# A change to a kernel

A Trainium2 kernel in Tile. Each change is traced through the code before it is run; then its result is given, and at the end why.

## The inputs

From the reference program:

~~~python
D_MODEL = 2048
BATCH = 1
SEQ = 256
DEPTH = 2
CTX_LEN = 256
GRID_W = 64
D_MIX = D_MODEL
HEAD_DIM = 128
ATTN_W = D_MIX // 2
N_HEADS = ATTN_W // HEAD_DIM
N_KV_HEADS = 2
GQA_GROUP = N_HEADS // N_KV_HEADS
KV_W = N_KV_HEADS * HEAD_DIM
POOL_W = D_MIX // 4
POOL_WINDOWS = (2, 4, 8, 16)
POOL_GROUPS = len(POOL_WINDOWS)
POOL_GC = POOL_W // POOL_GROUPS
FOURIER_W = D_MIX - ATTN_W - POOL_W
FOURIER_GROUPS = 4
FOURIER_GC = FOURIER_W // FOURIER_GROUPS
OFF_Q = 0
OFF_K = OFF_Q + ATTN_W
OFF_V = OFF_K + KV_W
OFF_POOL = OFF_V + KV_W
OFF_FOURIER = OFF_POOL + POOL_W
OFF_GATE = OFF_FOURIER + FOURIER_W
IN_W = OFF_GATE + D_MIX
Q_BLOCK = 128
ROPE_THETA = 10000.0
AXIS_ROT = HEAD_DIM // 2
EPS = 1e-6
CHUNK = 64
N_EVEN = (DEPTH + 1) // 2
N_ODD = DEPTH // 2
ROPE_THETA_2 = 500000.0
NORM_EPS = 1e-5
A_HEADS = 8
A_HEAD_DIM = 128
A_ROPE_DIM = A_HEAD_DIM // 4
A_NOPE_DIM = A_HEAD_DIM - A_ROPE_DIM
A_V_DIM = 128
A_WIDTH = A_HEADS * A_V_DIM
A_Q_RANK = 512
A_KV_RANK = 256
def setup_inputs(seed=0):
    out = dict(first_inputs(seed))
    for name, value in second_inputs(seed + 1).items():
        if name != "x":
            out[name + "_2"] = value
    return out
def setup_inputs(seed=0):
    import zlib
    import numpy as np
    out = dict(_drawn_inputs(seed))
    spreads = {}
    factors = {'ctx': 2.764,
     'ada_b': 3.637,
     'norm_g': 4.535,
     'q_norm_g': 8.0,
     'k_norm_g': 8.0,
     'pool_scale': 6.022,
     'norm_xattn_2': 8.0,
     'norm_mem_2': 8.0,
     'final_norm_2': 8.079,
     'dsa_cq_norm_2': 3.866,
     'dsa_ckv_norm_2': 8.0,
     'dsa_kidx_norm_2': 3.577,
     'rwkv_w2_2': 3.572,
     'rwkv_a0_2': 3.548,
     'rwkv_k_k_2': 8.0,
     'rwkv_k_a_2': 6.28,
     'rwkv_ln_w_2': 6.966,
     'rwkv_ln_b_2': 7.308,
     's5_lam_re_2': 64.0,
     's5_lam_im_2': 22.056,
     's5_log_dt_2': 25.08,
     's5_b_re_2': 30.808,
     's5_b_im_2': 31.312,
     's5_c_re_2': 30.896,
     's5_c_im_2': 30.944,
     's5_b_glu_2': 39.678,
     'norm_ffn_2': 4.637}
    for name, (base, spread) in spreads.items():
        noise = np.random.default_rng([zlib.crc32(name.encode()), seed]).standard_normal(out[name].shape)
        drawn = base * np.exp(spread * noise) if base else spread * noise
        out[name] = jnp.asarray(drawn.astype(out[name].dtype))
    for name, factor in factors.items():
        out[name] = (out[name] * factor).astype(out[name].dtype)
    return out
~~~

## The kernel

This version passes the check below. Parts that the changes do not touch are left out, as marked.

~~~python
from collections import deque
from contextlib import ExitStack, contextmanager
from itertools import chain
from types import SimpleNamespace
import numpy as np
import concourse.bass as bass
import concourse.tile as tile
from concourse import mybir
F32 = mybir.dt.float32
F32R = mybir.dt.float32r
I32 = mybir.dt.int32
AF = mybir.ActivationFunctionType
# ... lines 13 to 16 left out
T = 256
D = 2048
KT = D // 128
# ... lines 20 to 23 left out
KB = 2
# ... lines 25 to 29 left out
HQ, K0, K1 = 3, 2, 4
# ... lines 31 to 157 left out
class Prog:
    def __init__(self, tc, a, o):
        self.tc, self.nc, self.a, self.o = tc, tc.nc, a, o
        self.bg = deque()
        self.credit = 0.0
        self.sub = 0.0
# ... lines 164 to 169 left out
    def pool(self, name, bufs=1, **kw):
# ... lines 171 to 177 left out
    def tick(self, n=1.0):
        self.credit += n
        while self.bg and self.credit >= 1:
            self.credit -= 1
            try:
                with self.tc.high_priority(offset=-self.bgp):
                    next(self.bg[0])
            except StopIteration:
                self.bg.popleft()
        if not self.bg:
            self.credit = 0.0
    def run(self, gen, rate=0.0):
        for _ in gen:
            self.tick(rate)
# ... lines 192 to 196 left out
    def step(self, gen, n, rate=0.0):
        for _ in range(n):
# ... lines 199 to 202 left out
    def col(self, key):
        o, n = _CO[key]
        return self.cols[:, o:o + n]
# ... lines 206 to 223 left out
    def acc(self, shape=(512,)):
        return self.ps.tile([128] + list(shape), F32, name="acc", bufs=4)
    def sm(self, shape=(512,)):
        return self.ps.tile([128] + list(shape), F32, name="sm", bufs=4)
    def held(self, op):
        if self.hold:
            self.tc.keep_in_program_order(op)
    def split(self, hi, lo, src):
# ... lines 232 to 249 stand in the diff
        t = p.tile([128, 2, KB, 512], F32R, name="w_first", tag=tag)
        w = p.tile([128, KB, 512], F32, name="w_raw")
        self.nc.sync.dma_start(w, W[r0:r0 + KB * 128, c0:c0 + 512].rearrange("(k p) c -> p k c", p=128))
        self.split(t[:, 0], t[:, 1], w)
        return t[:, 0], t[:, 1]
    def mm_t(self, accs, per, wh, wl, kk, cw, mt, xh, xl, start, stop):
        nc = self.nc
        nj = (cw + mt - 1) // mt
        for j in range(nj):
            m = min(mt, cw - mt * j)
            A = accs[j // per][:m, j % per]
            first, last = j % per == 0, (j % per == per - 1 or j == nj - 1)
            h, lo = wh[:, kk, mt * j:mt * j + m], wl[:, kk, mt * j:mt * j + m]
            nc.tensor.matmul(A, h, xh, start=(start and first), stop=False)
            nc.tensor.matmul(A, h, xl, start=False, stop=False)
            nc.tensor.matmul(A, lo, xh, start=False, stop=(stop and last))
    def mm_n(self, A, wh, wl, kk, cw, xh, xl, start, stop):
        nc = self.nc
        nc.tensor.matmul(A, xh, wh[:, kk, :cw], start=start, stop=False)
        nc.tensor.matmul(A, xl, wh[:, kk, :cw], start=False, stop=False)
        nc.tensor.matmul(A, xh, wl[:, kk, :cw], start=False, stop=stop)
    def dense_t(self, W, r0, nk, c0, ncols, X, ntok, evac, mt=128, cstep=512):
        per = 512 // ntok
        for cb in range(0, ncols, cstep):
            cw = min(cstep, ncols - cb)
            nj = (cw + mt - 1) // mt
            accs = [self.acc((per, ntok)) for _ in range((nj + per - 1) // per)]
            for k0 in range(0, nk, KB):
                n = min(KB, nk - k0)
# ... lines 279 to 286 stand in the diff
                    yield
            for b, A in enumerate(accs):
# ... lines 289 to 294 stand in the diff
            cw = min(512, ncols - cb)
            accs = {tb: (bank or self.acc)() for tb in tbs}
            for k0 in range(0, nk, KB):
                n = min(KB, nk - k0)
# ... lines 299 to 308 stand in the diff
                    yield
            for tb in tbs:
                evac(cb, tb, accs[tb][:, :cw])
# ... lines 312 to 314 left out
    def stat_add(self, st, src, g=None):
        nc = self.nc
        first = st["t"] is None
        if first:
            st["t"] = self.sqp.tile([128, 2, T], F32, name="sqacc", bufs=2)
        dst = st["t"] if first else self.sqp.tile([128, 2, T], F32, name="sqt", bufs=2)
        if g is None:
            nc.scalar.activation(dst, src, AF.Square)
        else:
            for i in range(2):
                nc.scalar.activation(dst[:, i], src[:, i], AF.Square, scale=g[:, i:i + 1])
        if not first:
            nc.vector.tensor_tensor(st["t"], st["t"], dst, op=ALU.add)
# ... lines 328 to 336 left out
    def bcast(self, cols, n):
        nc = self.nc
        bc = self.sm((512,))
        for b in range(n):
            nc.tensor.matmul(bc[:, b * 128:b * 128 + 128], cols[:, b:b + 1].to_broadcast([128, 128]), self.cst("ident"), start=b == 0, stop=b == n - 1)
        return bc
    def rstd_bc(self, st, eps, pair=True):
# ... lines 344 to 348 left out
        nc.vector.tensor_scalar(r[:, :n], ss[:, :n], 1.0 / D, eps, op0=ALU.mult, op1=ALU.add)
        self.pow_mhalf(r[:, :n], n)
        return self.bcast(r, n)[:, :n * 128]
    def scale_split(self, hl, src, g, p):
        nc = self.nc
        nc.scalar.mul(hl[:, 0], src, g)
        self.held(nc.vector.scalar_tensor_tensor(hl[:, 1], src, g, hl[:, 0].bitcast(F32), op0=ALU.mult, op1=ALU.subtract))
# ... lines 356 to 359 left out
    def scaled(self, x, g, p):
        hl = p.tile([128, KT, 2, T], F32R, name="hl")
        seen = set()
        def X(k):
# ... lines 364 to 385 stand in the diff
        acc = self.sm()
        c0 = part * D + cb * 512
        for k0 in range(0, KT, KB):
            w = self.raw(self.a["ada_w"][l], k0 * 128, KB, c0, 512, STAGS[k0 // KB % len(STAGS)])
            for kk in range(KB):
                k = k0 + kk
                j = k % 4
                nc.tensor.matmul(acc[32 * j:32 * j + 32], self.sc[:, k], w[:, kk], start=k < 4, stop=k >= KT - 4)
            yield
        sb = p.tile([128, 512], F32, name="ada_s", bufs=SBB)
        nc.scalar.copy(sb, acc)
# ... lines 397 to 399 left out
        cs = slice(part * 16 + 4 * cb, part * 16 + 4 * cb + 4)
        t5 = tp.rearrange("p q (j i) -> p q j i", j=4)
        for r in range(2):
            nc.vector.tensor_reduce(out[:, r, cs], t5[:, :, :, r], axis=AX.X, op=ALU.add)
        nc.vector.tensor_tensor(out[:, :, cs], out[:, :, cs], self.col(f"ada_b{l}")[:, cs].unsqueeze(1).to_broadcast([128, 2, 4]), op=ALU.add)
    def ada_slow(self, l, part, out, nr=2):
        nc = self.nc
        acc = self.sm()
        for cb in range(4):
            a = self.adp.tile([128, 2, 512], F32, name="ada_a", bufs=1) if nr == 2 else self.sqp.tile([128, 1, 512], F32, name="ada_c", tag="sqt", bufs=2)
            for k0 in range(0, KT, KB):
                w = self.raw(self.a["ada_w"][l], k0 * 128, KB, part * D + cb * 512, 512, "ada_raw" if nr == 2 else "wraw")
                for kk in range(KB):
                    k = k0 + kk
# ... lines 414 to 422 left out
        sb = self.wp.tile([128, KB, 512], F32, name="wraw", bufs=self.wraw)[:, 0]
# ... lines 424 to 427 left out
        cs = slice(part * 16, part * 16 + 16)
# ... lines 429 to 432 left out
    def attend_head(self, qT, kTs, vs, scale, out, p, bias=None):
        nc = self.nc
        nk = len(vs)
# ... lines 436 to 465 left out
        for kb in range(nk):
# ... lines 467 to 513 left out
        tb = p.tile([128, 2, 2, 2, 32], F32, name=name + "b")
# ... lines 515 to 545 left out
    def rope_nat(self, d1, d2, x1, x2, c, s, p):
        nc = self.nc
        sh = list(x1.shape)
        cb, sb = c.unsqueeze(1).to_broadcast(sh), s.unsqueeze(1).to_broadcast(sh)
# ... lines 550 to 579 left out
    def four_gen(self, l, nt, xtb, X, br, p):
        nc, a = self.nc, self.a
        us = []
        def evac(cb, tb, ps):
            if not us:
                us.append(p.tile([128, nt // 128, 512], F32, name="u", tag="u4" if l else "u"))
            nc.scalar.copy(us[0][:, tb], ps)
# ... lines 587 to 592 left out
        cw = p.tile([128, 4, 2, 128], F32, name="fourCW")
        for h in range(2):
            pc = self.sm((4, 128))
            nc.tensor.matmul(pc.rearrange("p a b -> p (a b)"), Fc[:, h], fw.rearrange("p a b -> p (a b)"), start=True, stop=True)
            nc.scalar.copy(cw[:, :, h], pc)
        yield from self.dense_n(a["w_in"][l], 0, KT, 2048, 512, X, xtb, evac, None if l else self.sm)
        u = us[0]
        for g in range(4):
            py = self.sm((512,))
            for r in range(nt // T):
# ... lines 603 to 607 left out
                for h in range(2):
                    nc.tensor.matmul(py[:, r * T:r * T + T], cw[:, g, h], fx[:, h], start=(r == 0 and h == 0), stop=(h == 1 and r == nt // T - 1))
            nc.scalar.copy(br[:, :, 12 + g], py[:, :nt].rearrange("p (r t) -> p r t", t=T))
            yield
    def layer1(self, l, xc, adac, st, st_out):
        nc, a = self.nc, self.a
        last = l == 1
        nt = T if last else 2 * T
        RATE = R1 if last else R0
        self.pbufs = 3 if last else 4
        W, WO = a["w_in"][l], a["w_out"][l]
        with ExitStack() as es:
            hp = es.enter_context(self.pool(f"hl{l}"))
            if last:
                br = es.enter_context(self.pool("br1")).tile([128, 1, KT, T], F32, name="br")
            else:
# ... lines 624 to 631 stand in the diff
                bc = p.tile([128, 2, T], F32, name="bc")
                def norms():
                    nc.scalar.copy(bc.rearrange("p a b -> p (a b)"), self.rstd_bc(st, 1e-6, pair=False))
                def gains(c):
                    for r in range(2):
                        nc.vector.scalar_tensor_tensor(A[:, r, c], adac[:, r, 16 + c.start:16 + c.stop], 1.0, self.col(f"norm_g{l}")[:, c], op0=ALU.add, op1=ALU.mult)
                def modulate(k, r):
                    t1 = p.tile([128, T], F32, name="nt", bufs=2 if last else 4)
                    nc.vector.tensor_tensor(t1, xc[:, r, k], bc[:, r], op=ALU.mult)
                    nc.scalar.activation(t1, t1, AF.Identity, scale=A[:, r, k:k + 1], bias=adac[:, r, k:k + 1])
                    s = slice(r * T, r * T + T)
                    self.split(hl[:, k, 0, s], hl[:, k, 1, s], t1)
                pg = self.pool_gen(l, nt, xtb, X, br, pp)
                if not last:
                    def scaled(cb):
                        if cb == 0:
                            norms()
                        gains(slice(4 * cb, 4 * cb + 4))
                        for k in range(4 * cb, 4 * cb + 4):
                            for r in range(2):
                                modulate(k, r)
                    adas = [self.ada(0, part, cb, adac, p) for cb in range(4) for part in range(2)]
# ... lines 654 to 690 left out
            with self.pool(f"at{l}") as p:
                if last:
                    self.bg.append(self.ada_slow(1, 2, self.adac1, 1))
                    self.sub = RATE
# ... lines 695 to 698 left out
                def kv_evac(cb, tb, ps):
                    nc.scalar.copy(vN[:, tb].rearrange("p a b -> p (a b)"), ps[:, 256:512])
                    late.append(self.qk_finish(ps[:, :256], 2, tb, f"k_norm_g{l}", ktab, kT, p))
                late = []
                def turns(gen, n):
                    self.step(gen, n, RATE)
                    while late:
                        late.pop(0)()
                        if late:
                            self.step(gen, 1, RATE)
                            n += 1
                    return n
                def gate_evac(c0):
                    def f(j, ps):
                        n = ps.shape[1]
                        sg = p.tile([128, 512], F32, name="sg", tag="att_P", bufs=self.pbufs)
                        nc.scalar.activation(sg, ps.rearrange("p a b -> p (a b)"), AF.Silu)
                        k = c0 // 128 + j
                        bv = br[:, 0, k:k + n] if last else br[:, :, k]
                        nc.vector.tensor_tensor(bv, bv, sg.rearrange("p (a b) -> p a b", a=2), op=ALU.mult)
# ... lines 719 to 725 stand in the diff
                    qd = self.dense_n(W, 0, KT, g * 512, 512, X, xtb,
                                      lambda cb, tb, ps: late.append(self.qk_finish(ps, 4, tb, f"q_norm_g{l}", qtab, qT, p)))
                    turns(qd, K0)
                    self.run(qd, RATE)
                    gt = gates(1024, 1536) if g == 0 else gates(0, 512)
                    n = 15 - turns(gt, K1)
                    def head(h, r):
                        def put(ov):
                            nc.vector.tensor_copy(br[:, r, 4 * g + h], ov)
                        if r == 0:
                            return self.attend_head(qT[:, h, :T], [kT[:, g]], [vN[:, b, g] for b in range(4)], HD ** -0.5, put, p)
                        return self.attend_head(qT[:, h, T:], [kT[:, g, T:]], [vN[:, b, g] for b in (2, 3)], HD ** -0.5, put, p)
                    nr = nt // T
                    for _ in self.pipeline(head(h, r) for h in range(4) for r in range(nr)):
                        m = min(n, 2 // nr + (nr == 1))
                        n -= m
                        self.step(gt, m, RATE)
                    self.run(gt, RATE)
            if last:
                self.flush()
            op = es.enter_context(self.pool(f"lo{l}"))
            mx = op.tile([128, KT, 2, T], F32R, name="mx") if last else hp.tile([128, KT, 2, 512], F32R, name="hl")
            for k in range(KT):
# ... lines 749 to 768 stand in the diff
        nc = self.nc
        st = self.stat()
        mT = self.a["memT"].rearrange("(k p) t -> p k t", p=128)
        for k in range(0, KT, 2):
            w = self.wp.tile([128, KB, 512], F32, name="wraw", bufs=self.wraw)[:, :, :T]
            nc.sync.dma_start(w, mT[:, k:k + 2])
            self.stat_add(st, w)
# ... lines 776 to 778 left out
        self.rstd_cols(ss[:, :2], D, 1e-5, self.mrc)
        nc.scalar.copy(self.mrb, self.bcast(self.mrc, 2)[:, :T])
        yield
    def rstd_cols(self, ss, n, eps, out):
        nc = self.nc
        nc.vector.tensor_scalar(out, ss, 1.0 / n, eps, op0=ALU.mult, op1=ALU.add)
        self.pow_mhalf(out, ss.shape[-1])
# ... lines 786 to 792 stand in the diff
        cap = dp.tile([128, 2, T], F32, name="cap")
        nc.scalar.dma_start(cap, a["k_cap"])
        sf = dp.tile([128, 1], I32, name="sf")
        nc.scalar.dma_start(sf, a["start_frame"].to_broadcast([128, 1]))
        pos = dp.tile([128, 2], F32, name="pos")
        ang = dp.tile([128, 2, 24], F32, name="ang")
        cs = dp.tile([128, 2, 2, 24], F32, name="cs")
        def positions():
# ... lines 801 to 805 left out
            self.sincos(f2(ang), 48, f2(cs[:, 1]), f2(cs[:, 0]), dp)
        cos_a, sin_a = cs[:, 0, :, :16], cs[:, 1, :, :16]
        cos_i, sin_i = cs[:, 0, :, 16:], cs[:, 1, :, 16:]
        ckvT = dp.tile([128, 2, 2, T], F32R, name="ckvT")
# ... lines 810 to 812 left out
        def to_T(src, n, g, out, tb):
# ... lines 814 to 817 left out
            nc.vector.tensor_tensor(t[:, :n], tp[:, :n], g.unsqueeze(2).to_broadcast([128, n, 128]), op=ALU.mult)
            s = slice(tb * 128, tb * 128 + 128)
            self.split(out[:, :n, 0, s], out[:, :n, 1, s], t[:, :n])
# ... lines 821 to 829 left out
        def kv_evac(cb, tb, ps):
# ... lines 831 to 839 left out
            to_T(n[:, :256], 2, self.col("ckv_g"), ckvT, tb)
            kk = dp.tile([128, 2, 2, 64], F32, name="kk")
# ... lines 842 to 845 left out
            self.rope_nat(kr[:, 96:112].unsqueeze(1), kr[:, 112:128].unsqueeze(1), kf[:, :16].unsqueeze(1), kf[:, 16:].unsqueeze(1), cos_a[:, tb], sin_a[:, tb], dp)
# ... lines 847 to 849 left out
            self.rope_nat(kk[:, 1, 0, 0:8].unsqueeze(1), kk[:, 1, 0, 8:16].unsqueeze(1), ki[:, 0:8].unsqueeze(1), ki[:, 8:16].unsqueeze(1), cos_i[:, tb], sin_i[:, tb], dp)
# ... lines 851 to 856 left out
            s = slice(tb * 128, tb * 128 + 128)
            nc.scalar.copy(kiT[:, s], tp[:, 1])
            nc.scalar.copy(Kf[96:128, :, s], tp[96:128, 0].unsqueeze(1).to_broadcast([32, 8, 128]))
        cq = self.dense_n(W, 0, KT, 0, 512, X, [0, 1], cq_evac, pre=[(wp, "cqT"), (wp, "qT")])
        self.step(cq, NS)
        factors()
        positions()
# ... lines 864 to 871 stand in the diff
            p3 = ps.rearrange("p (h d) -> p h d", h=8)
            nc.scalar.copy(q[:, :, 16:], p3[:, :, 16:])
            self.rope_nat(q[:, :, 0:8], q[:, :, 8:16], p3[:, :, 0:8], p3[:, :, 8:16], cos_i[:, tb], sin_i[:, tb], dp)
# ... lines 875 to 877 left out
            nc.scalar.copy(qiT[:, cb // 128:cb // 128 + 4, tb * 128:tb * 128 + 128], tp)
        self.step(fill, 3)
        self.run(self.dense_n(a["qidx_w"], 0, 4, 0, 1024, Xq, [0, 1], qi_evac))
        bias = dp.tile([128, 2, T], F32, name="bias")
        def uk_evac(j, ps):
            nc.scalar.copy(Kf[:96, j:j + ps.shape[1]], ps[:96])
        for tb in range(2):
            sc = dp.tile([128, T], F32, name="score", bufs=2)
            for i0 in range(0, 8, 2):
                lg = [self.sm((2, T)) for _ in range(2)]
# ... lines 888 to 890 left out
                for hh in range(2):
                    rl = dp.tile([128, 2, T], F32, name="rl", tag="big", bufs=2)
                    nc.scalar.activation(rl, lg[hh], AF.Relu)
# ... lines 894 to 911 left out
        def q_evac(cb, tb, ps):
# ... lines 913 to 919 left out
            nc.scalar.copy(qT[:, cb // 128:cb // 128 + 4, tb * 128:tb * 128 + 128], tp)
        self.run(self.dense_t(a["uk_w"], 0, 2, 0, 768, Xkv, T, uk_evac, mt=96, cstep=384))
        self.run(self.dense_n(a["uq_w"], 0, 4, 0, 1024, Xq, [0, 1], q_evac))
        vh = wp.tile([128, 2, 1024], F32, name="vh", tag="cqT")
        self.run(self.dense_n(a["uv_w"], 0, 2, 0, 1024, Xkv, [0, 1], lambda cb, tb, ps: nc.scalar.copy(vh[:, tb, cb:cb + 512], ps)))
        def head(h):
            def put(ov):
                self.split(ya[:, h, 0], ya[:, h, 1], ov)
            return self.attend_head(qT[:, h], [Kf[:, h]], [vh[:, b, h * 128:h * 128 + 128] for b in range(2)], A_SCALE, put, dp, bias=bias)
        for _ in self.pipeline(head(h) for h in range(8)):
            self.step(fill, 2)
    def shift_mix(self, ps, bc, mu, out, p, m=128):
        nc = self.nc
        n = ps.shape[1]
# ... lines 934 to 936 left out
        nc.vector.tensor_tensor(h[:m, :n, 1:], ps[:m], bc[:m].unsqueeze(1).to_broadcast([m, n, T]), op=ALU.mult)
# ... lines 938 to 940 left out
    def lora_gen(self, hl, bc, wa, gl, p):
        nc = self.nc
        mu = self.col("mu_lora")
        def lora_evac(j, ps):
            if j == 0:
# ... lines 946 to 952 stand in the diff
    def rkv_gen(self, hl, bc, g, rT, kT, vT, p):
        for t, key, c0 in ((kT, "mu_k", 1024), (rT, "mu_r", 0), (vT, "mu_v", 2048)):
# ... lines 955 to 961 stand in the diff
        for part in (((kT, "mu_k", 1024), (rT, "mu_r", 0)), ((vT, "mu_v", 2048),)):
            accs = [[self.acc((2, T)) for _ in range(2)] for _ in part]
            for k0 in range(0, KT, KB):
                hl = q.tile([128, KB, 2, T], F32R, name="mhl", bufs=2)
                for i in range(KB):
                    self.scale_split(hl[:, i], x[:, k0 + i], gn[:, k0 + i:k0 + i + 1], q)
                for A, (_, _, c0) in zip(accs, part):
                    wh, wl = self.weights(self.a["even_w_in_2"][0], k0 * 128, KB, 880 + c0 + 512 * g, 512)
                    for kk in range(KB):
                        k = k0 + kk
                        self.mm_t(A, 2, wh, wl, kk, 512, 128, hl[:, kk, 0], hl[:, kk, 1], k == 0, k == KT - 1)
                    yield
            for A, (t, key, _) in zip(accs, part):
                for i in range(2):
                    mu = self.col(key)[:, 4 * g + 2 * i:4 * g + 2 * i + 2]
                    self.shift_mix(A[i], bc, mu, lambda n, t=t, i=i: t[:, 2 * i + n], p)
# ... lines 978 to 998 left out
    def rwkv_prep(self, s, BKt, wa, p):
# ... lines 1000 to 1010 left out
        for tb in range(2):
# ... lines 1012 to 1033 left out
        for j in range(4):
            cs = slice(j * 128, j * 128 + 128)
# ... lines 1036 to 1065 left out
            kb = p.tile([128, 2, 2, 2, 64], F32, name="kbh", tag="lk", bufs=2)
# ... lines 1067 to 1095 left out
        for tb in range(2):
# ... lines 1097 to 1156 left out
        for tb in range(2):
# ... lines 1158 to 1237 left out
    def even(self, xc, st, kv, st_out):
        nc, a = self.nc, self.a
        x = xc[:, 1]
        WO = a["even_w_out_2"][0]
        with ExitStack() as es:
# ... lines 1243 to 1246 left out
            ya = yp.tile([128, 8, 2, T], F32R, name="ya", tag="ya")
# ... lines 1248 to 1251 left out
            rT = [xc[:, 0, 4 * g:4 * g + 4] for g in range(2)]
            kT = [xc[:, 0, 8 + 4 * g:12 + 4 * g] for g in range(2)]
            with self.pool("ehl") as hp, self.pool("rwd") as rp:
                hl = hp.tile([128, KT, 2, T], F32R, name="hl")
                g = hp.tile([128, KT], F32, name="g12")
                nc.vector.tensor_tensor(g, self.col("final_norm_g"), self.col("norm_mix0"), op=ALU.mult)
                bc1, bcf = (hp.tile([128, T], F32, name=n) for n in ("bc1", "bcf"))
                f = self.sqp.tile([128, 2], F32, name="rstd_f", bufs=1)
                for k in range(KT):
                    self.scale_split(hl[:, k], xc[:, 0, k], g[:, k:k + 1], None)
# ... lines 1262 to 1265 left out
                    nc.scalar.copy(bc2, b[:, T:])
                    nc.scalar.copy(bcf, self.bcast(f, 2)[:, :T])
                with self.pool("dsw") as wp, self.pool("dsa") as dp:
# ... lines 1269 to 1275 stand in the diff
                self.rwkv_room(s0, rp)
                BKt = bkt(0)
                with self.pool("rws") as q:
                    self.bg.append(self.rkv_stream(x, bc2, 1, rT[1], kT[1], vT[1], q, q))
                    self.fill_prep = FA[0]
                    with self.pool("rwa0") as p:
# ... lines 1282 to 1288 stand in the diff
                    self.fill_prep = FB[0]
                    with self.pool("rwa1") as p:
                        self.rwkv_prep(s1, BKt, wa, p)
                    with self.pool("rwb") as p:
# ... lines 1293 to 1296 left out
                        room = yp.tile([128, 8, 2, T], F32R, name="mem0", tag="ya")
                        self.bg.append(self.memkv(0, kv[0], kv[1], p, room, mkv))
                        self.hold = True
                        _, self.fill_inv, self.fill_seq = FB
# ... lines 1301 to 1309 left out
                            self.rwkv_fin(s, g2, gl)
                        mkv[0]()
# ... lines 1312 to 1318 stand in the diff
        r = self.sqp.tile([128, 4], F32, name="rstd_m", bufs=1)
        t = self.sqp.tile([128, 2], F32, name="rstd_t", bufs=1)
# ... lines 1321 to 1324 left out
        nc.vector.tensor_scalar(r[:, :2], ss[:, :2], 1.0 / D, 1e-6, op0=ALU.mult, op1=ALU.add)
# ... lines 1326 to 1328 left out
        nc.vector.tensor_scalar(r[:, 2:], t, 1.0 / D, 1e-5, op0=ALU.mult, op1=ALU.add)
# ... lines 1330 to 1332 left out
    def middle_norm(self, xc, bc):
        g = self.col("final_norm_g")
        for k in range(KT):
            self.nc.vector.scalar_tensor_tensor(xc[:, 1, k], xc[:, 0, k], g[:, k:k + 1], bc, op0=ALU.mult, op1=ALU.mult)
            if k % 4 == 3:
                yield
    def memkv(self, l, kT, vN, p, room=None, end=None):
        nc = self.nc
        ka = [self.acc((2, T)) for _ in range(2)]
        va = [self.acc() for _ in range(2)]
        for k0 in range(0, KT, KB):
            m = p.tile([128, KB, T], F32, name="mm", bufs=2)
            i = KB * (k0 // KB % 2)
            hl = p.tile([128, KB, 2, T], F32R, name="mhl", bufs=2) if room is None else room[:, i:i + KB]
# ... lines 1347 to 1349 left out
            for c0 in (0, 512):
                wh, wl = self.weights(self.a["xattn_wkv_2"][l], k0 * 128, KB, c0, 512)
                for kk in range(KB):
                    first, last = k0 + kk == 0, k0 + kk == KT - 1
                    if c0 == 0:
                        self.mm_t(ka, 2, wh, wl, kk, 512, 128, hl[:, kk, 0], hl[:, kk, 1], first, last)
                        continue
                    for tb in range(2):
                        s = slice(tb * 128, tb * 128 + 128)
                        self.mm_n(va[tb], wh, wl, kk, 512, hl[:, kk, 0, s], hl[:, kk, 1, s], first, last)
                if c0 == 0 or k0 + KB < KT:
                    yield
        def evac():
            for i in range(2):
                nc.vector.tensor_tensor(kT[:, 2 * i:2 * i + 2], ka[i], self.mrb.unsqueeze(1).to_broadcast([128, 2, T]), op=ALU.mult)
                nc.scalar.mul(vN[:, i], va[i], self.mrc[:, i:i + 1])
        if end is None:
            evac()
        else:
            end.append(evac)
        yield
    def xattn(self, l, x, kv, st, st_out):
        nc, a = self.nc, self.a
        kT, vN = kv
        with self.pool(f"xa{l}") as p:
            qT = p.tile([128, 4, T], F32, name="xqT")
            def q_evac(j, ps, r):
                nc.vector.tensor_tensor(qT[:, j:j + 2], ps, r.unsqueeze(1).to_broadcast([128, 2, T]), op=ALU.mult)
            self.run(self.dense_norm(a["xattn_wq_2"][l], 512, x, st, self.col(f"norm_xattn{l}"), p, q_evac))
            ol = p.tile([128, 4, 2, T], F32R, name="xol")
            def head(h):
                def put(ov):
                    self.split(ol[:, h, 0], ol[:, h, 1], ov)
# ... lines 1383 to 1420 stand in the diff
        n = x.shape[1]
        t = p.tile([128, 3, n], F32, name=name + "_t", tag="ex_t")
# ... lines 1423 to 1439 left out
        for i, v in enumerate((h, k)):
# ... lines 1441 to 1515 left out
    def s5_block(self, p, dr, pw, pr, fb, blk):
# ... lines 1517 to 1581 left out
        gt = p.tile([128, 8, 2, 128], F32, name="gt")
# ... lines 1583 to 1590 left out
    def odd(self, x, uT, dr, kv, st, st_out):
        nc, a = self.nc, self.a
        GD, HD, KD, UD = dr
        with self.pool("ohz") as hp, ExitStack() as es:
            up = es.enter_context(self.pool("ou"))
# ... lines 1596 to 1610 left out
            def v_gen():
                for blk in range(8):
                    gt = sp.tile([128, 8, 2, 128], F32, name="gts", tag="st", bufs=3)
# ... lines 1614 to 1658 left out
            zh = hp.tile([128, KT, 2, T], F32R, name="hl")
            def glu_gen():
                for k0 in range(0, KT, KB):
                    for cb in range(2):
                        wh, wl = self.weights(a["s5_w_glu"], k0 * 128, KB, cb * 512, 512)
# ... lines 1664 to 1678 left out
            accs = [[self.acc((2, T)) for _ in range(2)] for _ in range(2)]
            glu = glu_gen()
            for B in range(4):
# ... lines 1682 to 1708 left out
                zs = up.tile([128, 4, T], F32, name="zs", tag="zs", bufs=1)
                for hb in range(2):
# ... lines 1711 to 1713 left out
                    for q in range(4):
                        ts = slice(128 * hb, 128 * hb + 128)
                        v3 = lambda v: v.rearrange("p (t c) -> p t c", t=4)
                        nc.vector.scalar_tensor_tensor(v3(zs[:, q, ts]), v3(uT[:, 4 * B + q, ts]), self.col("s5_d")[:, 4 * B + q:4 * B + q + 1], pz[:, :, 32 * q:32 * q + 32], op0=ALU.mult, op1=ALU.add)
                zB = uT[:, 4 * B:4 * B + 4]
                nc.scalar.activation(zB, zs, AF.Gelu_apprx_tanh)
                self.split(zh[:, 4 * B:4 * B + 4, 0], zh[:, 4 * B:4 * B + 4, 1], zB)
                if B:
                    self.step(glu, 4)
            self.run(glu)
# ... lines 1724 to 1726 left out
            yh = p.tile([128, KT, 2, T], F32R, name="yh")
            def glu_evac(j, ps):
                n = ps.shape[1]
                sg = p.tile([128, 2, T], F32, name="osg", bufs=2)
                for i in range(n):
                    nc.scalar.activation(sg[:, i], ps[:, i], AF.Sigmoid, bias=self.col("s5_b_glu")[:, j + i:j + i + 1])
                nc.vector.tensor_tensor(zT[:, j:j + n], zT[:, j:j + n], sg[:, :n], op=ALU.mult)
                self.split(yh[:, j:j + n, 0], yh[:, j:j + n, 1], zT[:, j:j + n])
# ... lines 1735 to 1748 stand in the diff
    def body(self):
        nc, a, es = self.nc, self.a, self.es
        pool = lambda *r, **k: es.enter_context(self.pool(*r, **k))
# ... lines 1752 to 1756 left out
        self.ps = pool("ps", space=PSUM)
        self.sqp = pool("sqp")
        xc = pool("resid").tile([128, 2, KT, T], F32, name="xc")
# ... lines 1760 to 1762 left out
        self.wraw, self.wbuf = WR, WB
        with self.pool("w1") as self.wp, self.pool("b1") as p:
            st = self.first(xc, p)
        self.bgp = 1000
        self.wraw, self.wbuf = WR2, WB2
        self.wp = pool("w2")
        self.second(xc, st)
    def first(self, xc, p):
        nc, a = self.nc, self.a
        adac, self.adac1 = (p.tile([128, 2, 48], F32, name=f"adac{l}") for l in range(2))
        self.sc = p.tile([128, KT, 32], F32, name="sc")
        nc.vector.memset(self.sc, 0.0)
        for r, key in enumerate(("c", "c_ctx")):
            nc.scalar.activation(self.sc[:, :, r], self.col(key), AF.Silu)
        self.rows = p.tile([128, _NROW], F32, name="rows")
        self.consts1 = p.tile([128, _N1 - _N0], F32, name="consts1")
        st = self.stat()
# ... lines 1780 to 1804 left out
        st = out
# ... lines 1806 to 1876 left out
~~~

## The check

Each version is built for the chip and then run in the instruction-level simulator with its race detector on. The run must end, and the outputs must be finite and agree with the reference within bounds. A version can fail by a data race, a semaphore race, a deadlock, NaN or inf, wrong values, a read of memory that it has not written, or a refusal by the build. The simulator fills memory that was never written with NaN and refuses most reads of bytes that still belong to an earlier tile. Tile gives a tile its slot at its first write; tiles of one tag take their slots in the order in which the code first writes them, while other ready work may be reordered; a deadlock over slots is found when the kernel is built. The race detector takes semaphore waits and drains, with what follows from them, as order. Queue order serves between TensorE's matmuls and transposes, except in the row-tile case below; on another engine it does not order a compute instruction's write after an earlier compute instruction's read, whatever the distance. It also counts as data races, when nothing orders them, two engines on one PSUM bank and 32-partition quadrant, reads included; two matmuls from different row tiles of one tiling mode into one bank and quadrant; and two Pool instructions in which different Q7 cores both read or both write the same 16 partitions, the cores being counted from each operand's start partition. A wait on an engine's compute instruction covers its earlier compute instructions. Most reads of SBUF or PSUM bytes last written under another tensor's name are refused, padding included.

## Change 1, to the kernel above

~~~diff
--- before.py
+++ after.py
@@ -232,18 +232,18 @@
         nc = self.nc
         nc.scalar.copy(hi, src)
         self.held(nc.vector.tensor_tensor(lo, src, hi.bitcast(F32), op=ALU.subtract))
-    def raw(self, W, r0, nk, c0, ncols, tag="wraw"):
+    def raw(self, W, r0, nk, c0, ncols, tag="wraw", kb=KB):
         p, bufs = {"wraw": (self.wp, self.wraw), "wl": (self.wp, self.wbuf), "ada_raw": (self.adp, 2)}[tag]
-        w = p.tile([128, KB, 512], F32, name="wraw", tag=tag, bufs=bufs)
+        w = p.tile([128, kb, KB * 512 // kb], F32, name="wraw", tag=tag, bufs=bufs)
         self.nc.sync.dma_start(w[:, :nk, :ncols], W[r0:r0 + nk * 128, c0:c0 + ncols].rearrange("(k p) c -> p k c", p=128))
         return w
-    def weights(self, W, r0, nk, c0, ncols):
-        nc = self.nc
-        w = self.raw(W, r0, nk, c0, ncols)
+    def weights(self, W, r0, nk, c0, ncols, kb=KB):
+        nc = self.nc
+        w = self.raw(W, r0, nk, c0, ncols, kb=kb)
         self.turn = (self.turn + 1) % 3
         p, n = (self.wx, 1) if self.wx and self.turn == 0 else (self.wp, self.wbuf)
-        wh = p.tile([128, KB, 512], F32R, name="wh", bufs=n)
-        wl = p.tile([128, KB, 512], F32R, name="wl", bufs=n)
+        wh = p.tile([128, kb, KB * 512 // kb], F32R, name="wh", bufs=n)
+        wl = p.tile([128, kb, KB * 512 // kb], F32R, name="wl", bufs=n)
         self.split(wh[:, :nk, :ncols], wl[:, :nk, :ncols], w[:, :nk, :ncols])
         return wh, wl
     def weights_in(self, p, tag, W, r0, c0):
@@ -279,8 +279,8 @@
                 wh, wl = self.weights(W, r0 + k0 * 128, n, c0 + cb, cw)
                 for kk in range(n):
                     k = k0 + kk
-                    xh, xl = X(k)
-                    self.mm_t(accs, per, wh, wl, kk, cw, mt, xh, xl, k == 0, k == nk - 1)
+                    xp = X(k)
+                    self.mm_t(accs, per, wh, wl, kk, cw, mt, xp[:, 0], xp[:, 1], k == 0, k == nk - 1)
                     if kk == 0 and self.sub:
                         self.tick(self.sub)
                 if k0 + KB < nk:
@@ -289,6 +289,34 @@
                 j0 = b * per
                 evac(cb // mt + j0, A[:, :min(per, nj - j0)])
             yield
+    def dense_p(self, W, r0, nk, c0, ncols, X, evac):
+        nc = self.nc
+        kb = 2 * KB
+        for cb in range(0, ncols, 256):
+            accs = [self.acc((2, T)) for _ in range(2)]
+            for k0 in range(0, nk, kb):
+                wh, wl = self.weights(W, r0 + k0 * 128, kb, c0 + cb, 256, kb)
+                for kk in range(kb):
+                    k = k0 + kk
+                    xp = X(k)
+                    for j, A in enumerate(accs):
+                        cs = slice(128 * j, 128 * j + 128)
+                        nc.tensor.matmul(A, wh[:, kk, cs], xp, start=k == 0, stop=False)
+                        nc.tensor.matmul(A[:, 1], wl[:, kk, cs], xp[:, 0], start=False, stop=k == nk - 1)
+                    if kk == 1 and self.sub:
+                        self.tick(self.sub)
+                if k0 + kb < nk:
+                    yield
+            evac(cb // 128, accs)
+            yield
+    def joined(self, f, p, bufs=1):
+        def evac(j, accs):
+            s = p.tile([128, 2, T], F32, name="joined", bufs=bufs)
+            for i, A in enumerate(accs):
+                self.nc.scalar.copy(s[:, i], A[:, 1])
+                self.nc.vector.tensor_tensor(s[:, i], A[:, 0], s[:, i], op=ALU.add)
+            f(j, s)
+        return evac
     def dense_n(self, W, r0, nk, c0, ncols, X, tbs, evac, bank=None, pre=()):
         pre = list(pre)
         for cb in range(0, ncols, 512):
@@ -299,10 +327,10 @@
                 wh, wl = self.weights_in(*pre.pop(0), W, r0 + k0 * 128, c0 + cb) if pre else self.weights(W, r0 + k0 * 128, n, c0 + cb, cw)
                 for kk in range(n):
                     k = k0 + kk
-                    xh, xl = X(k)
+                    xp = X(k)
                     for tb in tbs:
                         s = slice(tb * 128, tb * 128 + 128)
-                        self.mm_n(accs[tb][:, :cw], wh, wl, kk, cw, xh[:, s], xl[:, s], k == 0, k == nk - 1)
+                        self.mm_n(accs[tb][:, :cw], wh, wl, kk, cw, xp[:, 0, s], xp[:, 1, s], k == 0, k == nk - 1)
                     if kk == 0 and self.sub:
                         self.tick(self.sub)
                 if k0 + KB < nk:
@@ -364,22 +392,23 @@
             if k not in seen:
                 seen.add(k)
                 self.scale_split(hl[:, k], x[:, k], g[:, k:k + 1], p)
-            return hl[:, k, 0], hl[:, k, 1]
+            return hl[:, k]
         return X
     def dense_norm(self, W, ncols, x, st, g, p, evac, rate=0.0):
         X = self.scaled(x, g, p)
         r = []
-        gen = self.dense_t(W, 0, KT, 0, ncols, X, T, lambda j, ps: evac(j, ps, r[0]))
+        gen = self.dense_p(W, 0, KT, 0, ncols, X, self.joined(lambda j, ps: evac(j, ps, r[0]), p))
         self.step(gen, 2, rate)
         r.append(self.rstd_tile(st, 1e-5, p))
         return gen
     def add_evac(self, x, st=None):
         nc = self.nc
-        def f(j, ps):
-            n = ps.shape[1]
-            nc.vector.tensor_tensor(x[:, j:j + n], ps, x[:, j:j + n], op=ALU.add)
+        def f(j, accs):
+            for h in range(2):
+                for i, A in enumerate(accs):
+                    nc.vector.tensor_tensor(x[:, j + i], A[:, h], x[:, j + i], op=ALU.add)
             if st is not None:
-                self.stat_add(st, x[:, j:j + n])
+                self.stat_add(st, x[:, j:j + 2])
         return f
     def ada(self, l, part, cb, out, p):
         nc = self.nc
@@ -624,8 +653,8 @@
                 br = xc
                 self.adp = es.enter_context(self.pool("adp"))
             hl = hp.tile([128, KT, 2, 512], F32R, name="hl")
-            X = lambda k: (hl[:, k, 0], hl[:, k, 1])
-            Xt = lambda k: (hl[:, k, 0, :nt], hl[:, k, 1, :nt])
+            X = lambda k: hl[:, k]
+            Xt = lambda k: hl[:, k, :, :nt]
             xtb = [0, 1] if last else [0, 1, 2, 3]
             with self.pool(f"pl{l}") as pp, self.pool(f"nrm{l}") as p:
                 A = p.tile([128, 2, 16], F32, name="adaA")
@@ -719,7 +748,10 @@
                     return f
                 def gates(*cs):
                     for c0 in cs:
-                        yield from self.dense_t(W, 0, KT, 2560 + c0, 512, Xt, nt, gate_evac(c0))
+                        if last:
+                            yield from self.dense_p(W, 0, KT, 2560 + c0, 512, Xt, self.joined(gate_evac(c0), p))
+                        else:
+                            yield from self.dense_t(W, 0, KT, 2560 + c0, 512, Xt, nt, gate_evac(c0))
                 self.run(self.dense_n(W, 0, KT, 1024, 512, X, [0, 1, 2, 3], kv_evac), RATE)
                 for g in range(2):
                     qT = p.tile([128, 4, nt], F32, name="qT")
@@ -749,20 +781,20 @@
                 rt = lambda v: v.rearrange("p (r t) -> p r t", t=T)
                 self.split(rt(mx[:, k, 0, :nt]), rt(mx[:, k, 1, :nt]), br[:, :, k])
             def out_evac(j, ps):
-                n = ps.shape[1]
-                if not last:
-                    x0 = op.tile([128, 2, T], F32, name="x0", bufs=4)
-                    nc.gpsimd.dma_start(x0, a["xc0"][:, j * 128:j * 128 + 128].rearrange("r p t -> p r t"))
-                for i in range(n):
-                    for r in range(nt // T):
-                        xs = xc[:, r, j + i]
-                        nc.vector.scalar_tensor_tensor(xs, ps[:, i, r * T:r * T + T], adac[:, r, 32 + j + i:33 + j + i], xs if last else x0[:, r], op0=ALU.mult, op1=ALU.add)
-                if last:
-                    for s in st_out:
-                        self.stat_add(s, xc[:, 0, j:j + 2], self.col("final_norm_g")[:, j:j + 2] if s is st_out[1] else None)
-                else:
-                    self.stat_add(st_out, xc[:, :, j])
-            self.run(self.dense_t(WO, 0, KT, 0, D, lambda k: (mx[:, k, 0, :nt], mx[:, k, 1, :nt]), nt, out_evac), RATE)
+                x0 = op.tile([128, 2, T], F32, name="x0", bufs=4)
+                nc.gpsimd.dma_start(x0, a["xc0"][:, j * 128:j * 128 + 128].rearrange("r p t -> p r t"))
+                for r in range(2):
+                    nc.vector.scalar_tensor_tensor(xc[:, r, j], ps[:, 0, r * T:r * T + T], adac[:, r, 32 + j:33 + j], x0[:, r], op0=ALU.mult, op1=ALU.add)
+                self.stat_add(st_out, xc[:, :, j])
+            def out_evac_p(j, accs):
+                for h in range(2):
+                    for i, A in enumerate(accs):
+                        xs = xc[:, 0, j + i]
+                        nc.vector.scalar_tensor_tensor(xs, A[:, h], adac[:, 0, 32 + j + i:33 + j + i], xs, op0=ALU.mult, op1=ALU.add)
+                for s in st_out:
+                    self.stat_add(s, xc[:, 0, j:j + 2], self.col("final_norm_g")[:, j:j + 2] if s is st_out[1] else None)
+            Xm = lambda k: mx[:, k, :, :nt]
+            self.run(self.dense_p(WO, 0, KT, 0, D, Xm, out_evac_p) if last else self.dense_t(WO, 0, KT, 0, D, Xm, nt, out_evac), RATE)
             self.flush()
             self.sub = 0.0
     def mem_stat(self):
@@ -786,7 +818,7 @@
     def dsa(self, hl, f, factors, ya, dp, wp, fill):
         nc, a = self.nc, self.a
         W = a["even_w_in_2"][0]
-        X = lambda k: (hl[:, k, 0], hl[:, k, 1])
+        X = lambda k: hl[:, k]
         id_ = self.cst("ident")
         kidx_g = dp.tile([128, 64], F32, name="kidx_g")
         nc.scalar.dma_start(kidx_g, a["kidx_g"].to_broadcast([128, 64]))
@@ -864,8 +896,8 @@
         cqT = wp.tile([128, 4, 2, T], F32R, name="cqT", tag="cqT")
         self.run(cq)
         self.run(self.dense_n(W, 0, KT, 512, 368, X, [0, 1], kv_evac))
-        Xq = lambda k: (cqT[:, k, 0], cqT[:, k, 1])
-        Xkv = lambda k: (ckvT[:, k, 0], ckvT[:, k, 1])
+        Xq = lambda k: cqT[:, k]
+        Xkv = lambda k: ckvT[:, k]
         qiT = wp.tile([128, 8, T], F32, name="qiT", tag="qT")
         def qi_evac(cb, tb, ps):
             q = dp.tile([128, 8, 64], F32, name="qi", tag="big", bufs=2)
@@ -946,7 +978,7 @@
                 self.shift_mix(ps, bc, mu[:, 0:2], lambda i: (wa, gl[:, 0])[i], p)
             else:
                 self.shift_mix(ps, bc, mu[:, 2:3], lambda i: gl[:32, 1], p, m=32)
-        yield from self.dense_t(self.a["even_w_in_2"][0], 0, KT, 880 + 3072, 288, lambda k: (hl[:, k, 0], hl[:, k, 1]), T, lora_evac)
+        yield from self.dense_t(self.a["even_w_in_2"][0], 0, KT, 880 + 3072, 288, lambda k: hl[:, k], T, lora_evac)
         nc.scalar.activation(wa[:64], wa[:64], AF.Tanh)
         nc.scalar.activation(gl[:, 0], gl[:, 0], AF.Sigmoid)
         nc.scalar.activation(gl[:32, 1], gl[:32, 1], AF.Sigmoid)
@@ -955,7 +987,7 @@
             def evac(j, ps, t=t, key=key):
                 mu = self.col(key)[:, 4 * g + j:4 * g + j + ps.shape[1]]
                 self.shift_mix(ps, bc, mu, lambda i: t[:, j + i], p)
-            yield from self.dense_t(self.a["even_w_in_2"][0], 0, KT, 880 + c0 + 512 * g, 512, lambda k: (hl[:, k, 0], hl[:, k, 1]), T, evac)
+            yield from self.dense_p(self.a["even_w_in_2"][0], 0, KT, 880 + c0 + 512 * g, 512, lambda k: hl[:, k], self.joined(evac, p))
     def rkv_stream(self, x, bc, g, rT, kT, vT, p, q):
         nc = self.nc
         gn = self.col("norm_mix0")
@@ -1269,7 +1301,7 @@
                     fill = chain(self.middle_norm(xc, bc1), self.lora_gen(hl, bcf, wa, gl, rp), self.rkv_gen(hl, bcf, 0, rT[0], kT[0], vT[0], rp))
                     self.dsa(hl, f, factors, ya, dp, wp, fill)
                     self.run(fill)
-            Xa = lambda k: (ya[:, k, 0], ya[:, k, 1])
+            Xa = lambda k: ya[:, k]
             with self.pool("rw0") as rp:
                 bkt = lambda n: rp.tile([128, 2, 4, T], F32, name="BKt", tag="bkt")
                 s0 = self.rwkv_state(0, rT[0], kT[0], vT[0], rp)
@@ -1282,7 +1314,7 @@
                         self.rwkv_prep(s0, BKt, wa, p)
                     self.rwkv_mats(s0, BKt)
                     self.flush()
-                self.bg.append(self.dense_t(WO, 0, 8, 0, D, Xa, T, self.add_evac(x)))
+                self.bg.append(self.dense_p(WO, 0, 8, 0, D, Xa, self.add_evac(x)))
                 with self.pool("rw1") as rp1:
                     s1 = self.rwkv_state(1, rT[1], kT[1], vT[1], rp1)
                     BKt = bkt(1)
@@ -1312,7 +1344,7 @@
             yb = yp.tile([128, 8, 2, T], F32R, name="yb", tag="ya")
             for j in range(8):
                 self.split(yb[:, j, 0], yb[:, j, 1], xc[:, 0, 8 + j])
-            self.run(self.dense_t(WO, 1024, 8, 0, D, lambda k: (yb[:, k, 0], yb[:, k, 1]), T, self.add_evac(x, st_out)))
+            self.run(self.dense_p(WO, 1024, 8, 0, D, lambda k: yb[:, k], self.add_evac(x, st_out)))
     def middle_stats(self, st, f):
         nc = self.nc
         ss = self.sm((4,))
@@ -1383,38 +1415,29 @@
                 return self.attend_head(qT[:, h], [kT[:, h]], [vN[:, b, h * 128:h * 128 + 128] for b in range(2)], A_SCALE, put, p)
             for _ in self.pipeline(head(h) for h in range(4)):
                 pass
-            self.run(self.dense_t(a["xattn_wo_2"][l], 0, 4, 0, D, lambda k: (ol[:, k, 0], ol[:, k, 1]), T, self.add_evac(x, st_out)))
+            self.run(self.dense_p(a["xattn_wo_2"][l], 0, 4, 0, D, lambda k: ol[:, k], self.add_evac(x, st_out)))
     def ffn(self, l, x, st, st_out, rate=0.0):
         nc, a = self.nc, self.a
-        HT, NQ = 8, 8
+        HT, NQ = 16, 4
         with self.pool(f"ff{l}") as p:
             X = self.scaled(x, self.col(f"norm_ffn{l}"), p)
-            hid = [None] * NQ
             r2 = []
-            def up(q):
-                hid[q] = p.tile([128, HT, 2, T], F32R, name="hid", bufs=2)
-                def evac(j, ps):
-                    v = p.tile([128, 2, T], F32, name="ff_r", bufs=2)
-                    w = p.tile([128, 2, T], F32, name="ff_x", bufs=1)
-                    nc.scalar.activation(v, ps, AF.Relu)
-                    nc.vector.tensor_tensor(w, ps, r2[0].unsqueeze(1).to_broadcast([128, 2, T]), op=ALU.mult)
-                    nc.vector.tensor_tensor(v, v, w, op=ALU.mult)
-                    self.split(hid[q][:, j:j + 2, 0], hid[q][:, j:j + 2, 1], v)
-                gen = self.dense_t(a["ffn_up_2"][l], 0, KT, q * HT * 128, HT * 128, X, T, evac)
+            for q in range(NQ):
+                hid = p.tile([128, HT, 2, T], F32R, name="hid")
+                def evac(j, s):
+                    v = p.tile([128, 2, T], F32, name="ff_r")
+                    nc.scalar.activation(v, s, AF.Relu)
+                    nc.vector.tensor_tensor(s, s, r2[0].unsqueeze(1).to_broadcast([128, 2, T]), op=ALU.mult)
+                    nc.vector.tensor_tensor(v, v, s, op=ALU.mult)
+                    self.split(hid[:, j:j + 2, 0], hid[:, j:j + 2, 1], v)
+                gen = self.dense_p(a["ffn_up_2"][l], 0, KT, q * HT * 128, HT * 128, X, self.joined(evac, p))
                 if not r2:
                     self.step(gen, 2, rate)
                     r = self.rstd_tile(st, 1e-5, p)
                     nc.vector.tensor_tensor(r, r, r, op=ALU.mult)
                     r2.append(r)
                 self.run(gen, rate)
-            def down(q):
-                self.run(self.dense_t(a["ffn_down_2"][l], q * HT * 128, HT, 0, D, lambda k: (hid[q][:, k, 0], hid[q][:, k, 1]), T,
-                                      self.add_evac(x, st_out if q == NQ - 1 else None)), rate)
-            up(0)
-            for q in range(1, NQ):
-                up(q)
-                down(q - 1)
-            down(NQ - 1)
+                self.run(self.dense_p(a["ffn_down_2"][l], q * HT * 128, HT, 0, D, lambda k: hid[:, k], self.add_evac(x, st_out if q == NQ - 1 else None)), rate)
             self.flush()
     def exp_small(self, out, x, p, name):
         nc = self.nc
@@ -1735,14 +1758,14 @@
             for cb in range(2):
                 for i in range(2):
                     glu_evac(4 * cb + 2 * i, accs[cb][i])
-            self.run(self.dense_t(a["s5_w_glu"], 0, KT, 1024, 1024, lambda k: (zh[:, k, 0], zh[:, k, 1]), T, lambda j, ps: glu_evac(8 + j, ps)))
-            def out_evac(j, ps):
-                n = ps.shape[1]
-                for i in range(n):
-                    xv = x[:, j + i].rearrange("p (c t) -> p t c", t=8)
-                    nc.vector.tensor_tensor(xv, ps[:, i].rearrange("p (t c) -> p t c", t=8), xv, op=ALU.add)
-                self.stat_add(st_out, x[:, j:j + n])
-            self.run(self.dense_t(a["odd_w_out"], 0, KT, 0, D, lambda k: (yh[:, k, 0], yh[:, k, 1]), T, out_evac))
+            self.run(self.dense_p(a["s5_w_glu"], 0, KT, 1024, 1024, lambda k: zh[:, k], self.joined(lambda j, ps: glu_evac(8 + j, ps), p)))
+            def out_evac(j, accs):
+                for h in range(2):
+                    for i, A in enumerate(accs):
+                        xv = x[:, j + i].rearrange("p (c t) -> p t c", t=8)
+                        nc.vector.tensor_tensor(xv, A[:, h].rearrange("p (t c) -> p t c", t=8), xv, op=ALU.add)
+                self.stat_add(st_out, x[:, j:j + 2])
+            self.run(self.dense_p(a["odd_w_out"], 0, KT, 0, D, lambda k: yh[:, k], out_evac))
     def build(self):
         with ExitStack() as self.es:
             self.body()
~~~

### Trace

1. Hunks in order.
 - `raw`/`weights`: new `kb`, tile `[128, kb, KB*512//kb]`, same tags.
 - `dense_t`, `dense_n`: `X(k)` returns one AP, sliced by the caller.
 - `dense_p`: 256-column blocks, two `acc` banks, one 512-wide matmul per hi weight. `joined`: new tag "joined".
 - `scaled`, `dense_norm`, `add_evac`: AP pair, `dense_p`, list of accumulators.
 - `layer1`: `X`, `Xt`, `gates` and out-projection when `last`.
 - `dsa`, `lora_gen`, `rkv_gen`, `even`, `xattn`: AP pairs and `dense_p`.
 - `ffn`: `HT, NQ = 16, 4`, one `hid`.
 - `odd`: second GLU half and out projection.

2. Weight tile. Before: `[128, 2, 512]` F32, 4096 bytes per partition. With `kb=4`: `KB * 512 // kb` = 256, so `[128, 4, 256]`, 4096 bytes. `w[:, :4, :256]` is filled from rows r0..r0+511 through `"(k p) c -> p k c"`, and `split` writes all of `wh` and `wl`. nk is 16, 8, 16 or 4 in the calls, all multiples of 4; column counts 512, 1024, 2048 are multiples of 256. No tail is read unwritten.

3. `dense_p` arithmetic, nk=16, cb=0. Trip k=0: `matmul(A, wh[:, 0, cs], xp, start=True)` has `A` `[128,2,256]` and `xp` `[128,2,256]`: 512 fp32 outputs, exactly one 2 KiB bank. `A[:,0]` takes hi·xh and `A[:,1]` takes hi·xl. Then `A[:, 1]` gets `wl`·xh with start False. The first matmul set the bits on all 512 columns, so this adds. Trip k=7 adds to both halves. Trip k=15 has stop on the second matmul; the Trainium skill says `last_mm` has no observable effect on hardware, so there `A[:,0]` lacking its own stop loses nothing. Does the second group's start clear the first? j=1 uses a different `acc` tile, hence another bank. The sum of the halves is the old three products.

4. Operand shapes of `xp`. `hl[:, k]`, `ya[:, k]`, `ol[:, k]`, `zh[:, k]`, `yh[:, k]`, `hid[:, k]` and `cqT[:, k]` are `[128,2,256]`. In layer 1, `Xt` gives `hl[:, k, :, :256]` with row step 512: still two free dims. In layer 0, `Xt` goes to `dense_t`, where `xp[:, 0]` is 512 wide, as before. `Xm` likewise.

5. `joined`. `scalar.copy(s[:, i], A[:,1])`, then `tensor_tensor(s[:, i], A[:,0], s[:, i])`. VectorE has one PSUM input, so the rule of at most one PSUM tensor input holds. Could ScalarE and VectorE meet on one bank? For a given A the add reads the `s[:, i]` that the copy writes, so it follows. For i=1 the copy is on another bank. Both halves of `s` are written before `f(j, s)`.

6. Evacuators. `add_evac` adds `A[:,0]` and `A[:,1]` to `x[:, j+i]`, j = cb//128 = 0, 2, 4…; one PSUM input each. `out_evac_p` scales both halves by the same `adac` column: distributive. In `odd`, `A[:, h]` is permuted as before. `glu_evac` still receives a `[128,2,T]` tile, from PSUM or SBUF; ScalarE and VectorE may read either.

7. Late binding. `dense_norm` steps twice before `r.append`. With nk=16 the yields fall at k0=0, 4, 8, and evac comes in step 4. Step 2 < 4, so `r[0]` exists. `ffn` has the same: `r2` is filled after step 2.

8. PSUM slots. `acc` has 4 banks. Old `dense_t` at T=256 held 2 for 512 columns over 8 yields; the new one holds 2 over 4 yields, twice. With `dense_n` on two tbs beside `fill`: 2+2=4. Yields per 512 columns stay 8 (nk=8: 4), so step counts such as `n = 15 - turns(gt, K1)` keep their totals.

9. Moved evacuation in `gates`, `last`. For g=1, `gates(0, 512)`: previously evacs at steps 8 and 16; now at 4, 8, 12, 16. Step 12 multiplies `br[:, 0, 4:6]`, which `put` writes for heads h=0,1 of g=1. Has `put` run? `turns(gt, 4)` with two entries in `late` makes 5 steps, n=10. If each pipeline yield stands for one head, m=3 gives steps 6–8, 9–11, 12–14, 15. So step 12 is in the third yield's body. If two heads are finished by then, `br[:, 0, 4:6]` holds their output; if only one is, head 5 is read before its write. The body of `pipeline` and the use of `HQ` are left out, so this stays open. Steps 4 and 8 touch heads 0–3, finished in g=0. For g=0 the columns are 8–15, branch outputs written in earlier blocks.

10. `ffn`. `hid` is `[128,16,2,256]`, 32 KiB, one slot; before 2×16 KiB. Is `hid` of q=1 written before down(0) has read it? The up matmuls may go ahead, but the split waits for the slot's release, and down(0) does not depend on it. The four passes cover rows q·2048, total 8192 as before. `v`·`s` after `s *= r2` gives relu(x)·x·r². Space: ff_r 2×2 KiB + ff_x 2 KiB = 6 KiB becomes ff_r 2 + joined 2 KiB.

11. `joined` elsewhere: 2 KiB more in `at1`, `rwd`, `xa`, and in each of two pools in `odd`. The totals cannot be formed from the printed lines.

12. `rkv_gen` writes `t[:, j+i]`, for `kT` and `rT` in `xc[:, 0]`, two columns at a time. In `fill`, `middle_norm`, the reader of `xc[:, 0]`, is chained first, so its reads precede in program order. `hl` was made before that from `xc[:, 0, k]`.

13. Weighing. Arithmetic, banks, shapes and slots close on printed lines. The riskiest new access is the gate at step 12 on `br[:, 0, 4:6]`; its order rests on unseen lines, with a stale or unwritten read as the alternative. Growth of 2 KiB in each of the pools of step 11 is a smaller doubt. The forecast is a pass, with moderate confidence.

Verdict before the run: it passes the check (chance of passing: 58 in 100).

### Result

The version read memory that it had not written, or went out of bounds.

~~~text
RuntimeError: Attempt to read data for sbuf tensor br_5682 (id: 778) accessed memory that's potentially conflicting with
  - wraw_5168 (line 237, 
~~~

## Trying a fix

Step 9's open alternative happened: `br_5682` is the attention `br`, read by the gate multiply before `put`. Line 237 belongs to `wraw_5168`, `raw`'s tile, likely the bytes' earlier tenant; the message is cut there. The repair must keep gate step 12 behind the pipeline, retaining `dense_p`.

~~~diff
--- before.py
+++ after.py
@@ -761,5 +761,5 @@
                     self.run(qd, RATE)
                     gt = gates(1024, 1536) if g == 0 else gates(0, 512)
-                    n = 15 - turns(gt, K1)
+                    n = (11 if last and g else 15) - turns(gt, K1)
                     def head(h, r):
                         def put(ov):
~~~

With `last` and g=1, `turns` takes 5 steps and the pipeline at most 6, so step 12 falls to `self.run(gt, RATE)`, after every `put`. Heads 0 to 3 come from g=0, and g=0 gates columns 8 to 15. No tile is added and the gate generator still holds two `acc` banks. Later sections, not reached by the failed run, remain the main risk. Chance of passing: 77 in 100.

The patched version passed the check.

The pass confirms that keeping gate step 12 behind the heads removes the refused read; it does not show which head was late, and the patched version was not run on a chip. The patch cures the fault and keeps `dense_p`. It gives up the code-order interleaving of steps 12 to 15 with the heads of g=1. No other printed budget needs the same change: for g=0 the gates read columns 8 to 15.

## Why change 1 failed

The check's rule decides: most reads of bytes that still belong to an earlier tile are refused, this one included. Before the change, `15` kept the evacuation of columns 4–7, at step 16, for `self.run(gt, RATE)` after all heads. A chip would be harmed (not run): the code's order gates stale bytes, then `put` overwrites them with an ungated head.

The trace in hindsight. Step 9 reached the place and counted it correctly, then left the matter open. Step 13 forecast a pass all the same, though it named this gate as the riskiest new access.

The printed constant gave the warning, though it does not show how many heads are finished at each yield: `15` is exactly one less than the old evacuation step. The change moved half of that evacuation to step 12 and kept 15, so the protection was gone. The fitting bound was 11.

Step 8 is right that the total stays the same, 16 steps, but that does not settle `n = 15 - turns(gt, K1)`. The line limits which steps run before the last head is done, and so which evacuations wait for `self.run(gt, RATE)`. The doubt of step 11 about 2 KiB pool growth did not come about: the patched version passed.

To carry over. When a change moves a generator's evacuations to earlier yields, recompute each step budget that keeps an evacuation behind its producers. A constant one below the old evacuation step can be the sign of such a budget.
